# A change to a kernel

A Trainium2 kernel in raw Bass. Each change is traced through the code before it is run; then its result is given, and at the end why.

## The inputs

From the reference program:

~~~python
D_MODEL = 1024
BATCH = 1
SEQ = 256
DEPTH = 1
CONV_WIDTH = 512
CONV_K = 31
HGRN_HEADS = 4
HGRN_DK = 128
HGRN_DV = 128
HGRN_KW = HGRN_HEADS * HGRN_DK
HGRN_VW = HGRN_HEADS * HGRN_DV
CHUNK = 64
MEM_LEN = 256
XA_HEADS = 4
XA_HEAD_DIM = D_MODEL // XA_HEADS
N_GROUPS = 4
EXPERTS_PER_GROUP = 8
N_EXPERTS = N_GROUPS * EXPERTS_PER_GROUP
TOP_K = 2
D_FF = 512
EPS = 1e-6
ROUTER_BIAS_SCALE = 0.01
_COLS = (CONV_WIDTH, CONV_WIDTH, HGRN_KW, HGRN_KW, HGRN_VW, HGRN_VW, D_MODEL, D_MODEL)
IN_COLS = sum(_COLS)
SPLITS = [sum(_COLS[:i]) for i in range(1, len(_COLS))]
DEPTH_2 = 2
GRID_W = 64
CTX_LEN = 256
HEAD_DIM = 64
NA_HEADS = D_MODEL // 2 // HEAD_DIM
NA_WIN_ROWS = 8
NA_WIN_COLS = 16
DIFF_HEAD_DIM = 64
DIFF_V_DIM = 2 * DIFF_HEAD_DIM
DIFF_HEADS = D_MODEL // 2 // DIFF_V_DIM
NA_WIDTH = NA_HEADS * HEAD_DIM
DIFF_QK_WIDTH = DIFF_HEADS * 2 * DIFF_HEAD_DIM
DIFF_V_WIDTH = DIFF_HEADS * DIFF_V_DIM
ATTN_OUT_WIDTH = NA_WIDTH + DIFF_V_WIDTH
CONV_WIDTH_2 = 3
def setup_inputs(seed=0):
    out = dict(first_inputs(seed))
    for name, value in second_inputs(seed + 1).items():
        if name != "x":
            out[name + "_2"] = value
    return out
def setup_inputs(seed=0):
    import zlib
    import numpy as np
    out = dict(_drawn_inputs(seed))
    spreads = {}
    factors = {'norm_mix_g': 2.85,
     'conv_ln_b': 13.709,
     'hgrn_onorm_g': 5.743,
     'norm_xa_g': 8.0,
     'norm_mem_g': 3.864,
     'router_group_b': 64.0,
     'router_expert_b': 21.376,
     'na_rpb_2': 4.899,
     'conv_b': 8.0,
     'conv_ln_g': 8.0,
     'norm_ffn_g': 8.0}
    for name, (base, spread) in spreads.items():
        noise = np.random.default_rng([zlib.crc32(name.encode()), seed]).standard_normal(out[name].shape)
        drawn = base * np.exp(spread * noise) if base else spread * noise
        out[name] = jnp.asarray(drawn.astype(out[name].dtype))
    for name, factor in factors.items():
        out[name] = (out[name] * factor).astype(out[name].dtype)
    return out
~~~

## The kernel

This version passes the check below. Parts that the changes do not touch are left out, as marked.

~~~python
from contextlib import ExitStack
import concourse.bass as bass
from concourse import mybir
F32 = mybir.dt.float32
U32 = mybir.dt.uint32
I32 = mybir.dt.int32
F32R = mybir.dt.float32r
ALU = mybir.AluOpType
ACT = mybir.ActivationFunctionType
AX = mybir.AxisListType
P = 128
T = 256
TT = T // P
D = 1024
KC = D // P
CW = 512
CC = CW // P
TAPS = 31
CHUNK = 64
XH = 4
XD = D // XH
GROUPS, PER_GROUP = 4, 8
EXPERTS = GROUPS * PER_GROUP
FF = 512
PLACES = 64
# ... lines 26 to 32 left out
NAH, HD = 8, 64
DH = 4
GRID = 64
KEYS = 2 * T
EPS = 1e-6
LAM_INIT = 0.2
RING = 6
# ... lines 40 to 42 left out
BATCH = 4
TURNS = MOD_LEVELS // BATCH + VECTORS - MOD_LEVELS
def u_in(j):
    return 3 * min(j, MOD_IN) + max(j - MOD_IN, 0)
# ... lines 47 to 80 left out
R_MIX, R_XA, R_MEM, R_FFN = 0, 8, 16, 24
R_CONVB, R_LNG, R_LNB, R_LB, R_ONORM, R_SUBLN, R_NG2, R_C, R_CCTX, R_END = 32, 36, 40, 44, 52, 53, 54, 102, 110, 118
R2_TAPS, R2_END = 0, TAPS * CC
R3_MODB, R3_CONV2, R3_END = 0, 72, 96
R4_END = 72
SCRATCH = 14336
def program(nc, x_in, mem, norm_mix_g, w_in, conv_w, conv_b, conv_ln_g, conv_ln_b, conv_w_out, hgrn_lb_logits,
# ... lines 88 to 93 left out
    with ctx:
        def sb(name, shape, dt=F32):
            return ctx.enter_context(nc.sbuf_tensor(name, shape, dt))
        def sem(name):
            return ctx.enter_context(nc.semaphore(name))
        with ExitStack() as between:
            x_split, w_split, d_split, h_split = (
# ... lines 101 to 107 left out
        with ExitStack() as between:
            _, _, home_0, _, back_r, home_1, y_split = (
# ... lines 110 to 112 left out
        with ExitStack() as between:
            _, hi_r, _, ring_r, _, side_r, gate_r = (
# ... lines 115 to 117 left out
        ht = sb("ht", [P, KC, KEYS])
        scratch = sb("scratch", [P, SCRATCH])
        ring = sb("ring", [P, RING, UNIT])
        x = sb("x", [P, TT, D])
        side = sb("side", [P, 2, TT * D])
        cx = side[:, 0, :].rearrange("p (t d) -> p t d", t=TT)
        xn = side[:, 1, :].rearrange("p (t d) -> p t d", t=TT)
        gate_b = sb("gate_b", [P, D])
        mats = sb("mats", [P, 3, P])
        desc = sb("desc", [P, PER_GROUP + 4 * BATCH + KC])
        cols = sb("cols", [P, 4, P])
        means = sb("means", [P, 2, P])
# ... lines 130 to 140 left out
        mod_scale = sb("mod_scale", [P, 8, KC])
        silu_c = sb("silu_c", [P, KC, 32 + 2 * BATCH - 2])
        small = sb("small", [P, 96])
# ... lines 144 to 150 stand in the diff
        lo = ctx.enter_context(nc.psum_tensor("lo", [P, 4, 512], F32))
        hi = ctx.enter_context(nc.psum_tensor("hi", [P, 4, 512], F32))
        ident, flip8, rot = mats[:, 0, :], mats[:, 1, :], mats[:, 2, :]
        def part(at, *shape):
            n = 1
            for s in shape:
                n *= s
            v = scratch[:, at:at + n]
            if len(shape) == 1:
                return v
            if len(shape) == 2:
                return v.rearrange("p (a b) -> p a b", a=shape[0])
            return v.rearrange("p (a b c) -> p a b c", a=shape[0], b=shape[1])
# ... lines 164 to 170 left out
        unit_loaded = [sem(f"unit_loaded{s}") for s in range(RING)]
        unit_used = [sem(f"unit_used{s}") for s in range(RING)]
        x_loaded, mem_loaded, ctx_loaded = sem("x_loaded"), sem("mem_loaded"), sem("ctx_loaded")
        mats_loaded, rows_loaded, consts_loaded, bias_loaded = (sem(n + "_loaded") for n in ("mats", "rows", "consts", "bias"))
        gain_loaded, out_stored = sem("gain_loaded"), sem("out_stored")
        dve_chain, act_chain = sem("dve_chain"), sem("act_chain")
        set_up = sem("set_up")
        cols_turned, cols_ready = sem("cols_turned"), sem("cols_ready")
        col_math = sem("col_math")
        norm_sq, norm_std, norm_xn = sem("norm_sq"), sem("norm_std"), sem("norm_xn")
        norm_turned, norm_ready = sem("norm_turned"), sem("norm_ready")
        x_ready = sem("x_ready")
        def unit_of(n):
            return ring[:, n % RING, :]
        def as_cols(n):
            return unit_of(n).rearrange("p (k n) -> p k n", k=KC)
        def as_rows(n):
            return unit_of(n).rearrange("p (k n) -> p k n", k=4)
        def wait_unit(pe, n):
            pe.wait_ge(unit_loaded[n % RING], 32 * (n // RING + 1))
        def wait_used(eng, n):
            eng.wait_ge(unit_used[n % RING], n // RING + 1)
# ... lines 193 to 259 left out
        def early_weights(q):
            u, tile, a, d = early(q)
            home = (home_0, home_1)[q % 2][:].rearrange("p (k n) -> p k n", k=KC)
            if d is None and u < QUADS:
                n, h = U_QUADS + 15 * u + 5 * a, tile % 4
                w, rest = (v.rearrange("p (k n) -> p k n", k=KC)[:, :, h * P:h * P + P] for v in (unit_of(n), ring_r[:, n % RING, :]))
                return n, w, home, rest
            if d is None:
                n, h = up_unit(0, tile), tile % 2
                w, rest = (v.rearrange("p (a k n) -> p a k n", a=2, k=KC)[:, a, :, h * P:h * P + P] for v in (unit_of(n), ring_r[:, n % RING, :]))
                return n, w, home, rest
            n = down_units(0, u // 2)[u % 2]
            w, rest = (v.rearrange("p (k n) -> p k n", k=4)[:, :, 2 * d * P:2 * d * P + 2 * P] for v in (unit_of(n), ring_r[:, n % RING, :]))
            return n, w, home.rearrange("p k n -> p (k n)").rearrange("p (k n) -> p k n", k=4), rest
        def sg_of(tile):
            return (sg[:, 0], sg[:, 1], rstd_x, rstd_c)[tile % 4]
        def early_bank(q):
            _, tile, a, d = early(q)
            return hi[:, 2 + (q % 2 if d is None else d % 2), :].rearrange("p (e t) -> p e t", e=2)
        def x_sums(i, t):
            return 2 * TT + 1 + TT * (i - PAIRS) + t + 1
        def follows(q):
# ... lines 282 to 287 stand in the diff
            return n, as_cols(n)[:, :, (p % 4) * P:(p % 4 + 1) * P]
        def xa_rows(k):
            n = U_XV + k // 4
# ... lines 291 to 299 left out
        cg_sig, upad, acc = part(0, CC, T), part(1024, CC, 286), part(2168, CC, T)
        qT, kT, cum = part(3192, CC, T), part(4216, CC, T), part(5240, CC, T)
        eb = [part(6264, CC, T), part(0, CC, T)]
        qk = [part(7288, CC, T), part(1024, CC, T)]
        grT = part(8312, CC, T)
        vtok = side[:, 1, 0:TT * CW].rearrange("p (t n) -> p t n", t=TT)
        gcT, grT2 = part(9336, KC, T), part(11384, KC, T)
# ... lines 307 to 319 stand in the diff
        place, chosen, count = part(4608, TT, EXPERTS + 2), part(4736, TT, EXPERTS), part(4800, TT, EXPERTS)
        before_me, numbers = part(13440, P), part(13440 + P, PLACES)
        key, rank, spill, in_order = (part(4352 + EXPERTS * k, EXPERTS) for k in range(4))
        place_by, comb_by, tallied = part(4480, TT, EXPERTS), part(4544, TT, EXPERTS), part(3840, EXPERTS)
        above, taken, masked = part(8192, EXPERTS, EXPERTS), part(9216, EXPERTS, EXPERTS), part(10240, EXPERTS, EXPERTS)
        dn_w, dn_x = part(5120, UNIT), part(9216, KC, T)
        dn_sg, dn_h = part(11264, 4, T), part(12288, 4, T)
        def turn_of(m):
            return m // BATCH if m < MOD_LEVELS else MOD_LEVELS // BATCH + m - MOD_LEVELS
        def first_of(m):
            return m // BATCH * BATCH if m < MOD_LEVELS else m
        mrow = [(part(13440 + P + PLACES, 2 * T), tmp[:])[turn_of(m) % 2 if m < MOD_LEVELS else m % 2] for m in range(VECTORS)]
# ... lines 332 to 335 left out
        moe_gain = desc[:, PER_GROUP + 4 * BATCH:PER_GROUP + 4 * BATCH + KC]
# ... lines 337 to 345 left out
        UNITS = (("n", 0, 0), ("n", 0, 1), ("d", 0, 0), ("n", 1, 0), ("d", 0, 1), ("n", 1, 1), ("d", 1, 0), ("n", 2, 0),
                 ("d", 1, 1), ("n", 2, 1), ("d", 2, 0), ("d", 2, 1), ("d", 3, 0), ("d", 3, 1), ("n", 3, 0), ("n", 3, 1))
        APIECES = 24
        xw = part(8192, KC, 2 * T)
        def att_weights(q):
            n, i = U_ATT + q // 4, q % 4
            by_rows = q // 4 in (2, 5)
            w, rest = (v.rearrange("p (k n) -> p k n", k=KC) for v in (unit_of(n), ring_r[:, n % RING, :]))
            w, rest = (v[:, 2 * i:2 * i + 2, :] if by_rows else v[:, :, i * P:i * P + P] for v in (w, rest))
            home = gate_r[:] if q % 3 == 0 else side_r[:, 0, (q - 1) * D:q * D] if q < 3 else hi_r[:, (q % 3 - 1) * D:q % 3 * D]
            return w, home.rearrange("p (k n) -> p k n", k=2 if by_rows else KC), rest
        xT = x[:, :, :].rearrange("p t d -> p (t d)").rearrange("p (c t) -> p c t", c=KC)
# ... lines 358 to 363 stand in the diff
        rope_loaded = sem("rope_loaded")
        lev_diff, lev_exp, lev_qk, lev_s, lev_kept = (sem("lev_" + n) for n in ("diff", "exp", "qk", "s", "kept"))
        rms_sq, rms_ms, rms_std = (sem("rms_" + n) for n in ("sq", "ms", "std"))
        fm_turned, fm_copied, mix_mm, mix_math, cn_act = (sem(n) for n in ("fm_turned", "fm_copied", "mix_mm", "mix_math", "cn_act"))
        xa_q, xa_k, xa_v, xa_v1 = (sem("xa_" + n) for n in ("q", "k", "v", "v1"))
        sc_s, sc_nm, sc_e, sc_p, sc_t, sc_pt, sc_pv, sc_o = (sem("sc_" + n) for n in ("s", "nm", "e", "p", "t", "pt", "pv", "o"))
        rt_mm, rt_comb, rt_flag, act_in, act_out = (sem(n) for n in ("rt_mm", "rt_comb", "rt_flag", "act_in", "act_out"))
        ex_onehot, ex_weighted, ex_gathered, ex_hg, ex_sgd, ex_hd, ex_turned, ex_hTd, ex_back_turned, ex_back, ex_yd, ex_done = (
            sem("ex_" + n) for n in ("onehot", "weighted", "gathered", "hg", "sg", "h", "turned", "hT", "back_turned", "back", "y", "done"))
        dn_loaded, dn_gu, dn_sgd, dn_hd, dn_down, dn_added = (sem("dn_" + n) for n in ("loaded", "gu", "sg", "h", "down", "added"))
        moe_done, ex_wcol, ex_ylo = sem("moe_done"), sem("ex_wcol"), sem("ex_ylo")
        ex_order = sem("ex_order")
        wcol = small[:, 84:85]
        md_copied, md_turned, md_cols, md_scales = (sem("md_" + n) for n in ("copied", "turned", "cols", "scales"))
# ... lines 378 to 384 stand in the diff
        at_copied, at_rot, at_math = (sem("at_" + n) for n in ("copied", "rot", "math"))
        at_whi, at_wlo, at_wdone, at_xlo, at_half, at_rope, at_mhi, at_mlo = (
            sem("at_" + n) for n in ("whi", "wlo", "wdone", "xlo", "half", "rope", "mhi", "mlo"))
        na_bias = sem("na_bias")
        df_o, df_n = sem("df_o"), sem("df_n")
        cm_half, cm_out, cm_u, cm_tap, cm_v = (sem("cm_" + n) for n in ("half", "out", "u", "tap", "v"))
# ... lines 391 to 393 left out
        def _(sp):
            sp.dma_start(x[:], x_in[0].rearrange("(t p) d -> p t d", p=P)).then_inc(x_loaded, 16)
            for at, v in ((R_C, c_2), (R_MIX, norm_mix_g), (R_XA, norm_xa_g), (R_MEM, norm_mem_g), (R_FFN, norm_ffn_g),
# ... lines 397 to 400 left out
            def load(n, halves):
                if n >= RING:
                    sp.wait_ge(unit_used[n % RING], n // RING)
                for dst, src in halves():
                    sp.dma_start(dst, src).then_inc(unit_loaded[n % RING], 16)
# ... lines 406 to 497 left out
                sp.wait_ge(out_ready, 2 * t + 2)
                sp.dma_start(out[0, t * P:t * P + P, :], xn[:, t, :]).then_inc(out_stored, 16)
            sp.wait_ge(out_stored, 16 * TT)
# ... lines 501 to 514 stand in the diff
            pool.wait_ge(md_scales, 1)
            for dst, src in ((cos, k_rope[:, 0, :]), (sin, k_rope[:, 1, :])):
                pool.dma_start(dst, src).then_inc(rope_loaded, 16)
# ... lines 518 to 523 stand in the diff
                for r in range(2):
                    for a in range(T // GRID):
                        src = bass.AP(rpb_pad.tensor, (7 + a - 2 * t - r) * P, [[1, GRID], [15 * P, NAH], [1, GRID]])
# ... lines 527 to 532 stand in the diff
            def col(r, n=1, t=0):
                return cols[:, t, r:r + n]
            def norm_stats(r, src, turned=0, ready=None, squares=xn, halves=range(TT)):
                if 0 in halves:
                    link(act.activation(small[:, 82:83], eps[:], ACT.Sqrt))
                if turned:
                    act.wait_ge(norm_turned, turned)
                for t in halves:
                    if ready:
                        act.wait_ge(ready[0], TT * ready[1] - TT + t + 1)
                    act.activation(squares[:, t, :], src[:, t, :], ACT.Square, accum_out=ss[:, t:t + 1]).then_inc(norm_sq, 1)
                    act.wait_ge(norm_sq, TT * r + t + 1)
                    act.activation(std[:, t:t + 1], ss[:, t:t + 1], ACT.Sqrt, bias=eps[:], scale=1.0 / D).then_inc(norm_std, 1)
            def norm_out(i, off, scale, shift=None):
                for c in range(4, KC):
                    act.wait_ge(norm_turned, 4 * i + c // 2 + 1)
                    act.activation(ht[:, c, off:off + T] if off is not None else merged[:, c, :], hi[:, c // 2, (c % 2) * T:(c % 2 + 1) * T], ACT.Identity,
                                   scale=scale[:, c:c + 1], bias=shift[:, c:c + 1] if shift is not None else 0.0
                                   ).then_inc(norm_ready, 1)
# ... lines 552 to 554 left out
                act.dma_start(rows[at:at + s.shape[0], 0, :], s).then_inc(rows_loaded, 16)
            act.dma_start(rows[R_NG2:R_C, 0, :], norm_g_2.rearrange("l j (c p) -> (l j c) p", p=P)).then_inc(rows_loaded, 16)
            act.dma_start(rows[0:R2_END, 1, :], conv_w[0].rearrange("j (c p) -> (j c) p", p=P)).then_inc(rows_loaded, 16)
# ... lines 558 to 571 stand in the diff
            def mod_cols(m):
                act.wait_ge(md_turned, turn_of(m) + 1)
# ... lines 574 to 591 stand in the diff
                    mod_cols(BATCH - 1)
            for v in range(1, LEVELS + 4):
                if v <= LEVELS + 1:
                    act.wait_ge(lev_diff, v)
                    act.activation(eb[v % 2], eb[v % 2], ACT.Exp).then_inc(lev_exp, 1)
                if v == 1:
                    mod_copied(MOD_IN)
                elif v == 2:
# ... lines 600 to 602 left out
            act.activation(eb[0], acc, ACT.Square).then_inc(rms_sq, 1)
            mod_cols(MOD_LEVELS - 1)
            act.wait_ge(rms_ms, 1)
            act.activation(eb[1][:, 0, :], hi[:, 1, 0:T], ACT.Sqrt, bias=eps[:], scale=1.0).then_inc(rms_std, 1)
            act.wait_ge(mix_math, 2)
            for c in range(CC):
                act.activation(acc[:, c, :], acc[:, c, :], ACT.Silu, scale=col(R_LNG + c), bias=col(R_LNB + c)).then_inc(cn_act, 1)
            act.wait_ge(mix_mm, 2)
            act.activation(eb[0], hi[:, 2:4, :], ACT.Square).then_inc(rms_sq, 1)
            act.wait_ge(rms_ms, 2)
            link(act.activation(eb[0], hi[:, 0:2, :], ACT.Ln, bias=eps[:], scale=1.0))
            act.activation(eb[0], eb[0], ACT.Exp, scale=-0.5).then_inc(rms_std, 1)
# ... lines 615 to 617 left out
            def round_up(n, w, dst, step):
# ... lines 619 to 621 left out
                act.activation(dst, w, ACT.Copy).then_inc(gs_hi, 1)
# ... lines 623 to 717 left out
            def early_round(q):
                if q >= 2:
                    act.wait_ge(piece_done, q - 1)
                n, w, home, _ = early_weights(q)
# ... lines 722 to 726 left out
            def early_piece(q, ahead):
                _, tile, a, d = early(q)
# ... lines 729 to 781 left out
            def norm_hi(use, c, shift, dst, src):
                act.wait_ge(un_done, KC * use + c + 1)
                act.activation(dst, src, ACT.Identity, bias=shift[:, c:c + 1], scale=1.0).then_inc(xn_hi, 1)
            def hidden_hi(f, s):
                act.wait_ge(h_mul, FTILES * f + s + 1)
                act.activation(hs[:, s % 8, 0], ub[:, s % 2], ACT.Copy).then_inc(h_hi, 1)
            def up_tile(f, s):
# ... lines 789 to 791 left out
                act.activation(sg[:, s % 2], lo[:, 2 * (s % 2), T:2 * T], ACT.Copy).then_inc(g_half, 1)
                round_next(up_q(f, s, 0))
                act.wait_ge(g_sum, n + 1 - FTILES)
                act.activation(sg[:, s % 2], sg[:, s % 2], ACT.Silu).then_inc(g_silu, 1)
                round_next(up_q(f, s, 1))
# ... lines 797 to 812 stand in the diff
            def downs(f, p, use=None, meanwhile=None):
                for d in range(KC):
                    round_next(down_q(f, p, d))
# ... lines 816 to 822 left out
                elif use is not None:
# ... lines 824 to 832 left out
            def normed(use, shift):
                for c in range(KC):
                    norm_hi(use, c, shift, xs[:, c, 0], un[:, c])
# ... lines 836 to 839 left out
            for tile in range(EARLY_TILES, FTILES):
                act.wait_ge(piece_done, up_q(0, tile, 0) + 1)
                act.wait_ge(h_mul, tile - 1)
                act.activation(sg[:, tile % 2], lo[:, 2 * (tile % 2), 0:T], ACT.Silu).then_inc(g_silu, 1)
# ... lines 844 to 860 left out
            def att_round(q):
# ... lines 862 to 865 left out
                w, home, _ = att_weights(q)
# ... lines 867 to 906 left out
            def att_copy(i):
                kind, _, _ = UNITS[i]
# ... lines 909 to 953 left out
            for c in range(KC):
# ... lines 955 to 960 left out
                act.activation(vm[:, c], ub[:, c % 2], ACT.Copy, scale=col(R3_CONV2 + KC + c, 1, 2)).then_inc(cm_tap, 1)
# ... lines 962 to 980 left out
            act.activation(std[:], ss[:], ACT.Sqrt, bias=eps[:], scale=1.0 / D).then_inc(rms_std, 1)
        @block.tensor
        def _(pe):
            def mm(dst, lhsT, rhs, start=True, stop=True, **kw):
                return pe.matmul(dst, lhsT, rhs, start=start, stop=stop, **kw)
# ... lines 986 to 996 stand in the diff
                        ins = mm(dst(t), lhsT(k, t), as_cols(n)[:, k, :], k == 0, k == KC - 1)
                ins.then_inc(unit_used[n % RING], 1)
            def pair(ps, b):
                return lambda f: ps[:, b + f // 2, (f % 2) * T:(f % 2 + 1) * T]
            def norm(i):
                for t in range(TT):
                    pe.wait_ge(norm_xn, TT * i + t + 1)
                    for c in range(KC):
                        ins = pe.transpose(hi[:, c // 2, (c % 2) * T + t * P:(c % 2) * T + t * P + P], xn[:, t, c * P:c * P + P], ident)
                        if t == TT - 1 and c % 2:
# ... lines 1007 to 1014 stand in the diff
            pe.wait_ge(rows_loaded, 16 * 17)
            for t, n in enumerate((R_END, R2_END, R3_END, R4_END)):
# ... lines 1017 to 1023 stand in the diff
                q = m - first_of(m)
                if m >= MOD_LEVELS and j == 0:
                    pe.wait_ge(md_cols, turn_of(m - 4))
                n = u_mod(m) + j
                wait_unit(pe, n)
                for k in range(4):
                    for c in range(2):
                        for h in range(2):
                            g = 2 * h + k % 2
                            ins = mm(mbank[m][32 * g:32 * g + 32, c * T:c * T + T], silu_c[:, 4 * j + k, 2 * BATCH - 2 - 2 * q:2 * BATCH + 30 - 2 * q],
                                     as_rows(n)[:, k, c * 512 + h * T:c * 512 + h * T + T], q + j + c == 0 and k < 2, j == 1 and k >= 2,
                                     tile_position=(0, 32 * g), skip_group_check=True)
                ins.then_inc(unit_used[n % RING], 1)
# ... lines 1037 to 1039 left out
            def mod_turn(m):
                pe.wait_ge(md_copied, turn_of(m) + 1)
                n = m + 1 - first_of(m)
                turned = tbank[m][:, 0:2 * KC * n].rearrange("p (q v j h b) -> p j b q h v", q=n, v=2, j=2, h=2)
                for j in range(2):
# ... lines 1045 to 1060 stand in the diff
                    pe.wait_ge(consts_loaded, 16 * 8)
                if j == BATCH:
                    mod_turn(BATCH - 1)
            def blocks(b):
                return lambda h, t: lo[:, b + h // 2, (h % 2) * T + t * P:(h % 2) * T + t * P + P]
            pe.wait_ge(mix_fk, 1)
            pe.wait_ge(mix_gate, 3)
            for h in range(CC):
                for t in range(TT):
                    ins = mm(blocks(0)(h, t), kT[:, h, t * P:t * P + P], qT[:, h, t * P:t * P + P])
# ... lines 1071 to 1251 left out
            def scatter(i):
                for t in range(TT):
                    for h in range(2):
                        for a in range(2):
                            ins = mm(hi[:, 2 * t + h, :], back_r[:, t * P:t * P + P], y_split[:, a, h * 512:h * 512 + 512], i + a == 0, i == EX_TURNS - 1 and a == 1,
                                     skip_group_check=True)
# ... lines 1258 to 1301 left out
            def early_piece(q):
# ... lines 1303 to 1323 left out
                n, _, home, rest = early_weights(q)
                frees = q % 12 in (3, 7, 11)
                many = home.shape[1]
                for e in range(1 if d is None else 2):
                    dst, cut = early_bank(q)[:, e], slice(e * P, e * P + P)
                    for k in range(many):
                        rhs = xs[:, k] if d is None else hs[:, (4 * u + k) % 8]
                        last = k == many - 1
# ... lines 1332 to 1432 left out
            def step(q, dst, k, n, rhs):
                ins = mm(dst, wp[:, q % SLOTS, 0, k, :], rhs[:, k].rearrange("p a t -> p (a t)"), k == 0, False, skip_group_check=True)
                if k < len(freed(q)):
                    ins.then_inc(unit_used[freed(q)[k] % RING], 1)
# ... lines 1437 to 1451 left out
            def up_tile(f, s, use, stats):
# ... lines 1453 to 1459 left out
                else:
                    if s == 1 and stats is not None:
                        pe.wait_ge(sd_done, stats + 1)
                    for a in range(2):
# ... lines 1464 to 1473 stand in the diff
                piece(q + d, hi[:, d % 4, :], n, hs)
                if use is not None and d >= 2:
                    squared(use, d - 2)
            def first_two_downs(f, q, e, n):
                pe.wait_ge(h_lo, FTILES * f + FTILES - 1)
                pe.wait_ge(ev_done, e - 2)
# ... lines 1480 to 1486 left out
            def turn_out(d):
                pe.wait_ge(ev_done, E_FFN[4] + 2 * KC + d + 1)
# ... lines 1489 to 1562 left out
            def att_step(q, dst, k, tokens):
                _, home, rest = att_weights(q)
                xh, xl = (v[:, k].rearrange("p a t -> p (a t)")[:, 0:tokens] for v in (xs, hs))
# ... lines 1566 to 1578 left out
            def att_values(q, ps):
                pe.wait_ge(at_wlo, q + 1)
                _, home, rest = att_weights(q)
                for t in range(4):
                    for k in range(2):
                        c = q % 4 * 2 + k
                        xh, xl = (v[:, c, t // 2, t % 2 * P:t % 2 * P + P] for v in (xs, hs))
# ... lines 1586 to 1642 left out
            def att_turn(i):
                kind, _, _ = UNITS[i]
# ... lines 1645 to 1719 left out
        def _(dve):
            link = Link(dve, dve_chain)
            tt, ts, stt = dve.tensor_tensor, dve.tensor_scalar, dve.scalar_tensor_tensor
            def col(r, n=1, t=0):
                return cols[:, t, r:r + n]
# ... lines 1725 to 1727 left out
            def norm_rows(r, src):
                for t in range(TT):
                    rstd_of(r, t)
                    dst, rows_in = xn[:, t, :], src[:, t, :]
                    if r == 3:
                        dst, rows_in = dst.rearrange("q (c p) -> q p c", c=KC), rows_in.rearrange("q (p c) -> q p c", c=KC)
                    ts(dst, rows_in, rstd[:, t:t + 1], None, ALU.mult).then_inc(norm_xn, 1)
            def norm(i, r, src, off, scale, shift=None, meanwhile=None):
                norm_rows(r, src)
                if meanwhile:
                    meanwhile()
                for c in range(4):
                    dve.wait_ge(norm_turned, 4 * i + c // 2 + 1)
                    ps = hi[:, c // 2, (c % 2) * T:(c % 2 + 1) * T]
                    dst = ht[:, c, off:off + T] if off is not None else merged[:, c, :]
                    if shift is None:
                        ins = ts(dst, ps, scale[:, c:c + 1], None, ALU.mult)
                    else:
                        ins = ts(dst, ps, scale[:, c:c + 1], shift[:, c:c + 1], ALU.mult, ALU.add)
                    ins.then_inc(norm_ready, 1)
            def residual(n, dst, signal):
                for k in n:
                    wait_used(dve, k)
                for t in range(TT):
                    ps = hi[:, 2 * t:2 * t + 2, :].rearrange("p a n -> p (a n)")
                    tt(dst[:, t, :], ps, dst[:, t, :], ALU.add).then_inc(signal, 1)
            dve.memset(eps[:], EPS).then_inc(set_up, 1)
            dve.memset(means[:, 0, :], 1.0 / CW).then_inc(set_up, 1)
# ... lines 1756 to 1763 stand in the diff
                dve.tensor_copy(cols[:, t, 0:n], lo[:, 0, t * P:t * P + n]).then_inc(cols_ready, 1)
# ... lines 1765 to 1796 stand in the diff
            def diff(v):
                e = eb[v % 2]
                if v <= LEVELS:
                    c, o, half = halves(cum, v), halves(e, v), 1 << (v - 1)
                    edge = c[:, :, 0, half - 1:half].broadcast_to([P, CC * T // (2 * half), half])
                    link(tt(o[:, :, 0, :], edge, c[:, :, 0, :], ALU.subtract))
                    if v < LEVELS:
                        ins = tt(o[:, :, 1, :], c[:, :, 1, :], edge, ALU.subtract)
                    else:
                        ins = dve.tensor_copy(o[:, :, 1, :], c[:, :, 1, :])
                else:
                    def chunk(a, k):
                        return a[:, :, CHUNK * k:CHUNK * k + CHUNK]
                    def last(k):
# ... lines 1811 to 1819 left out
            def keep(v):
                dve.wait_ge(lev_s, v + 1)
                ps = lo[:, 2 * (v % 2):2 * (v % 2) + 2, :].rearrange("p a (b t s) -> p (a b) t s", b=2, t=TT)
                dve.copy_predicated(ST, masks[:, v, :].bitcast(U32).unsqueeze(1).unsqueeze(1).broadcast_to([P, CC, TT, P]), ps).then_inc(lev_kept, 1)
# ... lines 1824 to 1937 left out
            inside, hot1, hot2, rest = (part(4208 + 16 * k, TT, PER_GROUP) for k in range(4))
# ... lines 1939 to 2181 left out
            def normed(use, src, scale, shift, rstd_of_all, meanwhile=()):
                for c in range(KC + 1):
                    if c < KC:
                        scaled(un[:, c], src, c, scale, rstd_of_all)
                    if c in meanwhile:
                        rest_piece(meanwhile.index(c))
                    if c:
                        norm_lo(use, c - 1, shift)
# ... lines 2190 to 2432 left out
    masks = np.zeros((P, 8, P), f)
# ... lines 2434 to 2442 left out
    pair = np.arange(P) % HD // 2
# ... lines 2444 to 2448 left out
    desc = np.zeros((P, PER_GROUP + 4 * BATCH), f)
# ... lines 2450 to 2477 left out
~~~

## The check

Each version is built for the chip and then run in the instruction-level simulator with its race detector on. The run must end, and the outputs must be finite and agree with the reference within bounds. A version can fail by a data race, a semaphore race, a deadlock, NaN or inf, wrong values, a read of memory that it has not written, or a refusal by the build. The simulator fills memory that was never written with NaN and refuses most reads of bytes that still belong to an earlier tile. The race detector takes semaphore waits and drains, with what follows from them, as order. Queue order serves between TensorE's matmuls and transposes, except in the row-tile case below; on another engine it does not order a compute instruction's write after an earlier compute instruction's read, whatever the distance. It also counts as data races, when nothing orders them, two engines on one PSUM bank and 32-partition quadrant, reads included; two matmuls from different row tiles of one tiling mode into one bank and quadrant; and two Pool instructions in which different Q7 cores both read or both write the same 16 partitions, the cores being counted from each operand's start partition. A wait on an engine's compute instruction covers its earlier compute instructions. Most reads of SBUF or PSUM bytes last written under another tensor's name are refused, padding included.

## Change 1, to the kernel above

~~~diff
--- before.py
+++ after.py
@@ -144,7 +144,7 @@
         lbc = sb("lbc", [P, 2, CC])
         subln = sb("subln", [P, 1])
         zero = sb("zero", [P, 1])
-        masks = ht[:, :, T:T + P]
+        masks = side[:, 1, TT * CW:TT * D].rearrange("p (k n) -> p k n", k=KC)
         rows = tmp[:].rearrange("p (a b) -> p a b", b=P)
         cos, sin = silu_c[:].rearrange("p a b -> p (a b)")[:, 0:T], router_w[:].rearrange("p a b -> p (a b)")[:, 0:T]
         window, lam_in = tmp[:, 0:T], tmp[:, T:2 * T].rearrange("p (a b) -> p a b", a=4)
@@ -282,6 +282,14 @@
             return q < Q_ATTO or Q_ATTO + 4 <= q < Q_END
         def rows_of(n, i):
             return as_cols(n)[:, 2 * i:2 * i + 2, :].rearrange("p k n -> p (k n)")
+        IN_PIECES = 40
+        def in_weights(q):
+            n, i = u_in(q // 4), q % 4
+            by_rows = q // 4 == 4
+            w, rest = (v.rearrange("p (k n) -> p k n", k=KC) for v in (unit_of(n), ring_r[:, n % RING, :]))
+            w, rest = (v[:, 2 * i:2 * i + 2, :] if by_rows else v[:, :, i * P:i * P + P] for v in (w, rest))
+            home = (gate_r[:], side_r[:, 0, 0:D], side_r[:, 0, D:2 * D])[q % 3]
+            return w, home.rearrange("p (k n) -> p k n", k=2 if by_rows else KC), rest
         XA_COLS, XA_ROWS = 16, 16
         def cols_of(p):
             n = U_XQ + p // 4
@@ -307,13 +315,14 @@
         ST = ht[:, 0:CC, 0:T].rearrange("p h (t s) -> p h t s", t=TT)
         S01 = ht[:, CC:CC + 2, 0:T].rearrange("p a (b s) -> p a b s", b=2)
         oN = part(4216, CC, T)
-        reset = gate_b[:]
+        reset = part(0, CC * T)
         merged = side[:, 1, :].rearrange("p (c t) -> p c t", c=KC)
         LEVELS = 7
         xq, xk, xv = part(4096, KC, T), part(6144, KC, T), part(0, TT, D)
         xp, xpt, xo = part(2048, XH, TT, T), part(12 * D, 2, 2, T), part(4096, KC, T)
         sg, ub, sq = part(12288, 2, T), part(12800, 2, T), part(13312, 2, T)
         rstd_x, rstd_c = part(13824, T), part(14080, T)
+        first_squares, ADDS = sg[:, 0], KC - 2
         lg = part(4096, TT, GROUPS + EXPERTS)
         hg, onehot, weighted = part(0, KC, 2 * PLACES), part(1024, TT, 2, PLACES), part(1280, TT, 2, PLACES)
         ex_sg, ex_h, ex_hT, summed = part(1536, FF), tmp[:], part(2048, 4, 2 * PLACES), part(3584, T)
@@ -358,6 +367,7 @@
         cT = side[:, 0, :].rearrange("p (c t) -> p c t", c=KC)
         un = vm = merged
         u0 = ht[:, :, T:2 * T]
+        in_hi, in_lo, in_done, in_xlo = (sem("in_" + n) for n in ("hi", "lo", "done", "xlo"))
         mix_u = sem("mix_u")
         mix_cg, mix_q, mix_f, mix_v, mix_g, mix_gate = (sem("mix_" + n) for n in ("cg", "q", "f", "v", "g", "gate"))
         mix_fk, mix_ln_f, mix_scan, conv_step = (sem(n) for n in ("mix_fk", "mix_ln_f", "mix_scan", "conv_step"))
@@ -378,7 +388,7 @@
         ffn_gu, ffn_dn = sem("ffn_gu"), sem("ffn_dn")
         piece_hi, piece_lo, piece_done = (sem("piece_" + n) for n in ("hi", "lo", "done"))
         g_half, g_sum, g_silu, u_sum, h_mul, h_hi, h_lo = (sem(n) for n in ("g_half", "g_sum", "g_silu", "u_sum", "h_mul", "h_hi", "h_lo"))
-        ev_half, ev_done, sq_done, st_done, sd_done, rs_done = (sem(n) for n in ("ev_half", "ev_done", "sq_done", "st_done", "sd_done", "rs_done"))
+        ev_half, ev_done, sq_done, st_done, sd_done, rs_done, add_done = (sem(n) for n in ("ev_half", "ev_done", "sq_done", "st_done", "sd_done", "rs_done", "add_done"))
         un_done, xn_hi, xn_lo = sem("un_done"), sem("xn_hi"), sem("xn_lo")
         xg_ready, fin_sq, out_ready = (sem(n) for n in ("xg_ready", "fin_sq", "out_ready"))
         xs_hi, xs_lo, gs_hi, gs_lo, ds_hi, ds_lo = (sem(n) for n in ("xs_hi", "xs_lo", "gs_hi", "gs_lo", "ds_hi", "ds_lo"))
@@ -501,14 +511,16 @@
         @block.gpsimd
         def _(pool):
             pool.wait_ge(rows_loaded, 16 * 17)
-            for dst, src in ((masks, k_masks), (desc[:, 0:PER_GROUP + 4 * BATCH], k_desc), (moe_gain, norm_ffn_g[0].rearrange("(p c) -> p c", p=P)), (scratch[:, 13440:13440 + P + PLACES], k_rank)):
+            for dst, src in ((desc[:, 0:PER_GROUP + 4 * BATCH], k_desc), (moe_gain, norm_ffn_g[0].rearrange("(p c) -> p c", p=P)), (scratch[:, 13440:13440 + P + PLACES], k_rank)):
                 pool.dma_start(dst, src).then_inc(consts_loaded, 16)
-            pool.dma_start(cx, mem[0].rearrange("(t p) d -> p t d", p=P)).then_inc(mem_loaded, 16)
             pool.dma_start(router_w[:, :, 0:GROUPS], router_group_w[0].rearrange("(p k) n -> p k n", p=P)).then_inc(consts_loaded, 16)
             pool.dma_start(router_w[:, :, GROUPS:], router_expert_w[0].rearrange("(p k) n -> p k n", p=P)).then_inc(consts_loaded, 16)
             pool.dma_start(router_b[:, 0:GROUPS], router_group_b[0].partition_broadcast(P)).then_inc(consts_loaded, 16)
             pool.dma_start(router_b[:, GROUPS:], router_expert_b[0].partition_broadcast(P)).then_inc(consts_loaded, 16)
-            pool.wait_ge(mix_scan, 1)
+            pool.wait_ge(norm_turned, 4)
+            pool.dma_start(masks, k_masks).then_inc(consts_loaded, 16)
+            pool.wait_ge(in_done, IN_PIECES)
+            pool.dma_start(cx, mem[0].rearrange("(t p) d -> p t d", p=P)).then_inc(mem_loaded, 16)
             pool.dma_start(gate_b[:], final_norm_g.partition_broadcast(P)).then_inc(gain_loaded, 16)
             pool.wait_ge(norm_xn, 6)
             pool.dma_start(cx, ctx_2[0].rearrange("(t p) d -> p t d", p=P)).then_inc(ctx_loaded, 16)
@@ -518,6 +530,17 @@
             pool.wait_ge(ex_turned, EX_TURNS)
             for dst, src in ((window, k_window), (lam_in, diff_lambda_2[0].partition_broadcast(P))):
                 pool.dma_start(dst, src).then_inc(rope_loaded, 16)
+            def squares_added(use):
+                for d in range(1, KC - 1):
+                    pool.wait_ge(sq_done, KC * use + d + 1)
+                    n = ADDS * use + d - 1
+                    if d > 1:
+                        pool.wait_ge(add_done, n)
+                    elif use:
+                        pool.wait_ge(st_done, 2 * use)
+                    pool.tensor_tensor(first_squares, sq[:, 0] if d == 1 else first_squares, sq[:, d % 2], ALU.add).then_inc(add_done, 1)
+            squares_added(0)
+            squares_added(1)
             pool.wait_ge(at_wdone, 3)
             pool.wait_ge(at_xlo, 2 * KC)
             for t in range(TT):
@@ -527,6 +550,8 @@
                         pool.dma_start(bias[GRID * r:GRID * r + GRID, t::2, GRID * a:GRID * a + GRID], src).then_inc(bias_loaded, 16)
             pool.wait_ge(at_wdone, APIECES)
             pool.dma_start(gate_b[:], final_g_2.partition_broadcast(P)).then_inc(gain_loaded, 16)
+            for use in range(2, 6):
+                squares_added(use)
         @block.scalar
         def _(act):
             link = Link(act, act_chain)
@@ -558,14 +583,26 @@
             act.dma_start(rows[0:R3_CONV2, 2, :], mod_b_2[0].rearrange("(c p) -> c p", p=P)).then_inc(rows_loaded, 16)
             act.dma_start(rows[R3_CONV2:R3_END, 2, :], conv_w_2[0].rearrange("j (c p) -> (j c) p", p=P)).then_inc(rows_loaded, 16)
             act.dma_start(rows[0:R4_END, 3, :], mod_b_2[1].rearrange("(c p) -> c p", p=P)).then_inc(rows_loaded, 16)
+            def in_round(q):
+                if q % 4 == 0:
+                    wait_unit(act, u_in(q // 4))
+                if q >= 3:
+                    act.wait_ge(in_done, q - 2)
+                w, home, _ = in_weights(q)
+                act.activation(home, w, ACT.Copy).then_inc(in_hi, 1)
             act.wait_ge(set_up, 5)
             act.wait_ge(x_loaded, 16)
             norm_stats(0, x, 0)
+            in_round(0)
             act.wait_ge(cols_ready, 5)
+            for c in range(KC):
+                act.wait_ge(norm_turned, c // 2 + 1)
+                act.activation(x_split[:, 0, c], hi[:, c // 2, (c % 2) * T:(c % 2 + 1) * T], ACT.Identity, scale=col(R_MIX + c)).then_inc(norm_ready, 1)
+            in_round(1)
+            in_round(2)
             act.activation(silu_c[:, :, 2 * BATCH - 2], col(R_C, KC), ACT.Silu).then_inc(col_math, 1)
             act.activation(silu_c[:, :, 2 * BATCH - 1], col(R_CCTX, KC), ACT.Silu).then_inc(col_math, 1)
             act.activation(lbc[:, 0, :], small[:, 0:CC], ACT.Sigmoid).then_inc(col_math, 1)
-            norm_out(0, 0, col(R_MIX, KC))
             def mod_copied(m):
                 wait_used(act, u_mod(m) + 1)
                 act.activation(mrow[m], mbank[m], ACT.Copy).then_inc(md_copied, 1)
@@ -574,18 +611,22 @@
                 at = 2 * KC * first_of(m)
                 act.activation(mod[:].rearrange("p l m v c -> p (l m v c)")[:, at:2 * KC * (m + 1)], tbank[m][:, 0:2 * KC * (m + 1) - at], ACT.Copy).then_inc(md_cols, 1)
             for j in range(10):
+                for q in range(4 * j + 3, min(4 * j + 6, IN_PIECES)):
+                    in_round(q)
                 if j in (1, 2, 3, 5):
                     src, dst, fun, done = {1: (lo[:, 2:4, :], cg_sig, ACT.Sigmoid, mix_cg), 2: (lo[:, 0:2, :], qT, ACT.Silu, mix_q),
                                            3: (lo[:, 2:4, :], cum, ACT.Sigmoid, mix_f), 5: (lo[:, 2:4, :], grT, ACT.Silu, mix_g)}[j]
-                    wait_used(act, u_in(j))
+                    act.wait_ge(in_done, 4 * j + 4)
                     act.activation(dst, src, fun).then_inc(done, 1)
                 elif j == 4:
                     act.wait_ge(mix_fk, 1)
                     act.activation(eb[0], qk[0], ACT.Ln).then_inc(mix_ln_f, 1)
                 elif j >= 6:
-                    wait_used(act, u_in(j))
+                    act.wait_ge(in_done, 4 * j + 4)
                     dst = (gcT if j < 8 else grT2)[:, 4 * (j % 2):4 * (j % 2) + 4, :]
                     act.activation(dst, lo[:, 2 * (j % 2):2 * (j % 2) + 2, :], ACT.Sigmoid).then_inc(mix_gate, 1)
+                if 4 * j + 6 < IN_PIECES:
+                    in_round(4 * j + 6)
                 if j == BATCH - 1:
                     mod_copied(j)
                 if j == BATCH + 1:
@@ -797,16 +838,18 @@
                 if s not in EARLY:
                     hidden_hi(f, s)
             def squares(use, d, e):
-                n = KC * use + d
                 act.wait_ge(ev_done, e + d + 1)
-                if n >= 2:
-                    act.wait_ge(st_done, n - 1)
+                if d >= 2:
+                    act.wait_ge(add_done, ADDS * use + max(1, d - 2))
+                elif use:
+                    act.wait_ge(add_done, ADDS * use)
+                    act.wait_ge(st_done, 2 * use)
                 src = cT if use == 0 else xT
                 act.activation(sq[:, d % 2], src[:, d], ACT.Square).then_inc(sq_done, 1)
                 if d == KC - 2:
                     link(act.activation(small[:, 82:83], eps[:], ACT.Sqrt))
             def deviation(use):
-                act.wait_ge(st_done, KC * (use + 1))
+                act.wait_ge(st_done, 2 * (use + 1))
                 if use:
                     act.wait_ge(rs_done, use)
                 act.activation(rstd_x if use else rstd_c, lo[:, 3, 0:T], ACT.Sqrt, bias=eps[:], scale=P / D).then_inc(sd_done, 1)
@@ -986,11 +1029,30 @@
             def keep_busy(bank, n):
                 for _ in range(n):
                     mm(bank[:, 0:3 * P], ident, mats[:].rearrange("p a n -> p (a n)"), skip_group_check=True)
-            def to_features(n, dst, rhs, chunks, last=True):
-                for f in range(4):
-                    for k in range(chunks):
-                        ins = mm(dst(f), as_cols(n)[:, k, f * P:f * P + P], rhs(k), k == 0, k == chunks - 1)
-                ins.then_inc(unit_used[n % RING], 1)
+            def in_features(q, dst):
+                _, home, rest = in_weights(q)
+                for k in range(KC):
+                    if q == 0:
+                        pe.wait_ge(in_xlo, k + 1)
+                    xh, xl = (x_split[:, a, k, :] for a in range(2))
+                    ins = mm(dst, rest[:, k, :], xh, k == 0, False, skip_group_check=True)
+                    if q % 4 == 3 and k == KC - 1:
+                        ins.then_inc(unit_used[u_in(q // 4) % RING], 1)
+                    mm(dst, home[:, k, :], xh, False, False, skip_group_check=True)
+                    ins = mm(dst, home[:, k, :], xl, False, k == KC - 1, skip_group_check=True)
+                ins.then_inc(in_done, 1)
+            def in_rows(q):
+                _, home, rest = in_weights(q)
+                for t in range(TT):
+                    for k in range(2):
+                        c = q % 4 * 2 + k
+                        xh, xl = (x_split[:, a, c, t * P:t * P + P] for a in range(2))
+                        ins = mm(lo[:, t, :], xh, rest[:, k, :], c == 0, False, skip_group_check=True)
+                        if q % 4 == 3 and t + k == TT:
+                            ins.then_inc(unit_used[u_in(q // 4) % RING], 1)
+                        mm(lo[:, t, :], xh, home[:, k, :], False, False, skip_group_check=True)
+                        ins = mm(lo[:, t, :], xl, home[:, k, :], False, c == KC - 1, skip_group_check=True)
+                ins.then_inc(in_done, 1)
             def to_rows(n, dst, lhsT, tiles=TT):
                 for t in range(tiles):
                     for k in range(KC):
@@ -1007,8 +1069,6 @@
                             ins.then_inc(norm_turned, 1)
             def normed(i):
                 pe.wait_ge(norm_ready, KC * (i + 1))
-            def ht_all(k):
-                return ht[:, k, 0:T]
             def ht_tile(k, t):
                 return ht[:, k, t * P:t * P + P]
             pe.wait_ge(mats_loaded, 16)
@@ -1017,7 +1077,6 @@
                 ins = pe.transpose(lo[:, 0, t * P:t * P + n], rows[0:n, t, :], ident[0:n, 0:n])
             ins.then_inc(cols_turned, 1)
             norm(0)
-            normed(0)
             pe.wait_ge(cols_ready, 4)
             before = [None, None, (mix_u, 1), (mix_cg, 1), (mix_q, 1), (mix_f, 1), (mix_v, 1), (mix_g, 1), (mix_gate, 1), (mix_gate, 2)]
             def mod_unit(m, j):
@@ -1045,16 +1104,17 @@
                     for b in range(2):
                         ins = mm(turned[:, j, b], mrow[m][:, j * T + b * P:j * T + b * P + P], fold[:, 0:4 * n])
                 ins.then_inc(md_turned, 1)
-            pe.wait_ge(col_math, 2)
             for j in range(10):
-                n = u_in(j)
-                wait_unit(pe, n)
                 if before[j]:
                     pe.wait_ge(*before[j])
-                if j == 4:
-                    to_rows(n, lambda t: lo[:, t, :], ht_tile)
-                else:
-                    to_features(n, pair(lo, 2 * (j % 2)), ht_all, KC)
+                for q in range(4 * j, 4 * j + 4):
+                    pe.wait_ge(in_lo, q + 1)
+                    if j == 4:
+                        in_rows(q)
+                    else:
+                        in_features(q, pair(lo, 2 * (j % 2))(q % 4))
+                if j == 0:
+                    pe.wait_ge(col_math, 2)
                 if j < MOD_IN:
                     mod_product(j)
                 if j == 1:
@@ -1464,10 +1524,13 @@
                         if s + a > 1:
                             piece(up_q(f, s, a), lo[:, 2 * (s % 2) + a, :], KC, xs)
             def squared(use, d):
+                if d == KC - 2:
+                    pe.wait_ge(add_done, ADDS * (use + 1))
+                    mm(lo[:, 3, 0:T], means[:, 1, :], first_squares, True, False, skip_group_check=True).then_inc(st_done, 1)
                 if d == KC - 1:
                     keep_busy(lo[:, 0], 2)
-                pe.wait_ge(sq_done, KC * use + d + 1)
-                mm(lo[:, 3, 0:T], means[:, 1, :], sq[:, d % 2], d == 0, d == KC - 1, skip_group_check=True).then_inc(st_done, 1)
+                    pe.wait_ge(sq_done, KC * use + d + 1)
+                    mm(lo[:, 3, 0:T], means[:, 1, :], sq[:, d % 2], False, True, skip_group_check=True).then_inc(st_done, 1)
             def down(q, e, d, n, use):
                 if e + d >= 4:
                     pe.wait_ge(ev_done, e + d - 3)
@@ -1756,8 +1819,6 @@
             dve.memset(means[:, 1, :], 1.0 / P).then_inc(set_up, 1)
             dve.memset(silu_c[:], 0.0).then_inc(set_up, 1)
             dve.memset(upad[:, :, 0:TAPS - 1], 0.0).then_inc(set_up, 1)
-            link(dve.memset(reset, 1.0))
-            link(dve.memset(gate_b[:, 0::CHUNK], 0.0))
             link(dve.memset(zero[:], 0.0))
             dve.wait_ge(cols_turned, 1)
             for t, n in enumerate((R_END, R2_END, R3_END, R4_END)):
@@ -1765,32 +1826,67 @@
             dve.wait_ge(cols_ready, 4)
             tt(small[:, 0:CC], col(R_LB, CC), col(R_LB + CC, CC), ALU.subtract).then_inc(cols_ready, 1)
             link(ts(subln[:], col(R_SUBLN), 1.0 - LAM_INIT, None, ALU.mult))
-            norm(0, 0, x, 0, col(R_MIX, KC))
+            def in_rest(q):
+                dve.wait_ge(in_hi, q + 1)
+                w, home, rest = in_weights(q)
+                tt(rest, w, home.bitcast(F32), ALU.subtract).then_inc(in_lo, 1)
+            taps_done = [0]
+            def conv_tap():
+                j = taps_done[0]
+                taps_done[0] += 1
+                for c in range(CC if j < TAPS else 0):
+                    if j == 0:
+                        ins = ts(acc[:, c, :], upad[:, c, 0:T], col(R2_TAPS + c, 1, 1), col(R_CONVB + c), ALU.mult, ALU.add)
+                    else:
+                        dve.wait_ge(conv_step, j * CC + c + 1 - CC)
+                        ins = stt(acc[:, c, :], upad[:, c, j:j + T], col(R2_TAPS + j * CC + c, 1, 1), acc[:, c, :], ALU.mult, ALU.add)
+                    ins.then_inc(conv_step, 1)
+            norm_rows(0, x)
+            in_rest(0)
+            for c in range(KC):
+                dve.wait_ge(norm_ready, c + 1)
+                ps = hi[:, c // 2, (c % 2) * T:(c % 2 + 1) * T]
+                stt(x_split[:, 1, c], ps, col(R_MIX + c), x_split[:, 0, c].bitcast(F32), ALU.mult, ALU.subtract).then_inc(in_xlo, 1)
+            in_rest(1)
+            in_rest(2)
             dve.wait_ge(col_math, 3)
             link(ts(lbc[:, 1, :], lbc[:, 0, :], -1.0, 1.0, ALU.mult, ALU.add))
-            dve.wait_ge(mix_cg, 1)
-            wait_used(dve, u_in(0))
-            tt(upad[:, :, TAPS - 1:TAPS - 1 + T], lo[:, 0:2, :].rearrange("p a (b t) -> p (a b) t", b=2), cg_sig, ALU.mult).then_inc(mix_u, 1)
-            dve.wait_ge(mix_f, 1)
-            for c in range(CC):
-                link(ts(qk[0][:, c, :], cum[:, c, :], lbc[:, 1, c:c + 1], lbc[:, 0, c:c + 1], ALU.mult, ALU.add))
-            ts(kT, qk[0], -1.0, 1.0, ALU.mult, ALU.add).then_inc(mix_fk, 1)
-            wait_used(dve, u_in(4))
-            dve.tensor_copy(vtok, lo[:, 0:2, :]).then_inc(mix_v, 1)
-            dve.wait_ge(mix_ln_f, 1)
-            dve.wait_ge(mix_fk, 1)
-            dve.tensor_tensor_scan(cum.rearrange("p a b -> p (a b)"), reset, eb[0].rearrange("p a b -> p (a b)"), 0.0, ALU.mult, ALU.add
-                                   ).then_inc(mix_scan, 1)
-            dve.wait_ge(mix_u, 1)
-            for c in range(CC):
-                ts(acc[:, c, :], upad[:, c, 0:T], col(R2_TAPS + c, 1, 1), col(R_CONVB + c), ALU.mult, ALU.add).then_inc(conv_step, 1)
-            with dve.Fori(1, TAPS) as j:
-                for c in range(CC):
-                    dve.wait_ge(conv_step, j * CC + (c + 1 - CC))
-                    stt(acc[:, c, :], upad[:, c, bass.ds(j, T)], cols[:, 1, bass.ds(j * CC + c, 1)], acc[:, c, :], ALU.mult, ALU.add
-                        ).then_inc(conv_step, 1)
+            for j in range(10):
+                for q in range(4 * j + 3, min(4 * j + 6, IN_PIECES)):
+                    in_rest(q)
+                    if j >= 2:
+                        conv_tap()
+                if j == 1:
+                    dve.wait_ge(mix_cg, 1)
+                    dve.wait_ge(in_done, 4)
+                    tt(upad[:, :, TAPS - 1:TAPS - 1 + T], lo[:, 0:2, :].rearrange("p a (b t) -> p (a b) t", b=2), cg_sig, ALU.mult).then_inc(mix_u, 1)
+                elif j == 3:
+                    dve.wait_ge(mix_f, 1)
+                    for c in range(CC):
+                        link(ts(qk[0][:, c, :], cum[:, c, :], lbc[:, 1, c:c + 1], lbc[:, 0, c:c + 1], ALU.mult, ALU.add))
+                    ts(kT, qk[0], -1.0, 1.0, ALU.mult, ALU.add).then_inc(mix_fk, 1)
+                elif j == 4:
+                    dve.wait_ge(in_done, 20)
+                    dve.tensor_copy(vtok, lo[:, 0:2, :]).then_inc(mix_v, 1)
+                if 4 * j + 6 < IN_PIECES:
+                    in_rest(4 * j + 6)
+                if j == 1:
+                    dve.wait_ge(mix_u, 1)
+                    link(dve.memset(reset, 1.0))
+                    link(dve.memset(reset[:, 0::CHUNK], 0.0))
+                if j == 4:
+                    dve.wait_ge(mix_ln_f, 1)
+                    dve.wait_ge(mix_fk, 1)
+                    dve.tensor_tensor_scan(cum.rearrange("p a b -> p (a b)"), reset, eb[0].rearrange("p a b -> p (a b)"), 0.0, ALU.mult, ALU.add
+                                           ).then_inc(mix_scan, 1)
+                if j:
+                    conv_tap()
+                if j in (2, 5, 6):
+                    conv_tap()
+            while taps_done[0] < TAPS:
+                conv_tap()
             dve.wait_ge(mix_scan, 1)
-            wait_used(dve, u_in(9))
+            dve.wait_ge(in_done, IN_PIECES)
             link(dve.memset(ST, 0.0))
             def halves(a, v):
                 return a.rearrange("p h t -> p (h t)").rearrange("p (n a l) -> p n a l", a=2, l=1 << (v - 1))
~~~

### Trace

1. The hunks.
- `masks` moves from `ht` to `side[:, 1, 1024:2048]`.
- `in_weights`: 40 pieces, homes in `gate_r` and `side_r[:, 0]`, rest in `ring_r`.
- `reset` moves to `part(0, 1024)`, shared with `cg_sig` and `eb[1]`.
- `first_squares = sg[:, 0]` (scratch 12288 to 12544), `ADDS = 6`.
- New semaphores `in_hi`, `in_lo`, `in_done`, `in_xlo`, `add_done`.
- Pool: `masks` load after `norm_turned` 4, `cx` and `gate_b` loads after `in_done` 40, new `squares_added`.
- ScalarE: `in_round`, `x_split[:, 0]` read from `hi` for all eight c, new waits in `squares` and `deviation`.
- TensorE: `in_features`, `in_rows`, `squared` with two matmuls per use.
- VectorE: `in_rest`, `x_split[:, 1]` from `hi`, unrolled `conv_tap`, `reset` memsets moved.

2. First norm, banks of `hi`. Chunks 2b and 2b+1 share bank b, on all 128 partitions. ScalarE loop: `act.wait_ge(norm_turned, c // 2 + 1)`, then a read of `hi[:, c // 2, ...]`, `.then_inc(norm_ready, 1)`. VectorE loop: `dve.wait_ge(norm_ready, c + 1)`, then `stt` reads the same `ps`.
- c = 0: VectorE waits for `norm_ready` 1, which ScalarE's c = 0 gives, and reads `hi[:, 0, 0:256]`.
- ScalarE's c = 1 reads `hi[:, 0, 256:512]` after waiting only for `norm_turned` 1, already met.
- VectorE's c = 0 waits for 1, not 2, so it is not ordered after ScalarE's c = 1. ScalarE's c = 1 waits on nothing from VectorE's `stt`. `cols_ready` 5 and `in_round(0)` precede that `stt`, and `in_xlo` is awaited only by TensorE.
- c = 1: VectorE waits for 2, after both ScalarE reads of bank 0, while ScalarE's c = 2 is in bank 1. This trip is clean.
- c = 2, 4, 6 repeat the c = 0 pattern in banks 1, 2, 3.

The removed code kept the engines apart: VectorE took `range(4)`, banks 0 and 1, and `norm_out` took `range(4, KC)`, banks 2 and 3. The Trainium skill, page "PSUM — Partial Sum Buffer", states that a ScalarE read and a VectorE read of one bank and quadrant collide even on disjoint columns. The check counts reads too. So two engines read bank 0 with no order between them: a data race, missing its order on every schedule.

3. Could something stop the run before step 2? At build: `in_round` copies `w` from `ring` into a `home`, and `in_rest` writes `rest` through `ring_r`. The dtypes of `gate_r`, `side_r`, `ring_r` and `x_split` are in left-out lines. Shapes: column pieces are [128, 8, 128], 1024 elements, equal to D. Row pieces are [128, 2, 512], also 1024. `in_rows` writes 512 columns to `lo[:, t, :]`, one bank. Each `stt` has at most one PSUM tensor input. The Pool `tensor_tensor` has only scratch operands in SBUF. No printed operand is illegal.

4. Early order. VectorE runs `norm_rows(0, x)`, then `in_rest(0)`, which waits for `in_hi` 1. ScalarE's `in_round(0)` waits only for unit 0 to load. TensorE's `norm(0)` needs `norm_xn` 1 and 2, given before `in_rest(0)`. `cols_ready` 5 is given earlier on VectorE. No cycle blocks the way to the loops of step 2. Home 0 is `gate_r`. The memsets of `gate_b` are gone, and the `gate_b` load now waits for `in_done` 40, so those bytes have no earlier writer among the printed lines.

5. Home rotation. For q = 3, ScalarE waits for `in_done` 1, piece 0 finished, and rewrites home 0. VectorE's read of home 0 in `in_rest(0)` precedes `in_lo` 1, which TensorE awaited before piece 0. For q = 39 it waits for 37, meaning piece 36, and 36 % 3 = 39 % 3 = 0. `unit_used` fires on the last matmul reading `rest`, at q % 4 = 3, after `in_lo` q + 1. In `in_rows`, `t + k == TT` holds at t = 1, k = 1, the last read of `rest`. The reload of the slot is therefore ordered.

6. Piece loop, deadlock. ScalarE at j rounds 4j+3 to 4j+5, needing `in_done` up to 4j+3. It then waits for 4j+4, piece 4j+3, whose `in_lo` VectorE gives in its own trip j. At j = 1 TensorE's pieces 4 to 7 have no `before`. `mix_cg` follows `in_done` 8, `mix_u` follows that, and TensorE's j = 2 waits for it. VectorE's `in_rest(10)` comes after `mix_u`, and `in_round(10)` needs `in_done` 8, already met. At j = 4 ScalarE waits for `mix_fk`, given in VectorE's j = 3. `col_math` 2 is awaited after piece 3. The Silu activations follow `in_round(2)` and need nothing from TensorE. These waits all resolve. The `mod_product` lines are partly left out.

7. `reset`. The memset follows `dve.wait_ge(mix_u, 1)`, so the read of `cg_sig` is complete. `diff(1)` writes `eb[1]` after `dve.wait_ge(mix_scan, 1)`, which covers the scan's read.

8. `conv_tap`. Calls number 1 at j = 1, 3 each for j = 2 to 8 and 1 at j = 9 from the inner loop (22), 8 more from `if j` for j = 2 to 9, and 3 extra: 34. Calls past 31 run `range(0)`. The first call follows the `mix_u` wait. Tap 1, c = 0 waits for `conv_step` 1, and tap 30, c = 3 waits for 120. Both name the previous tap of that c.

9. `masks`. The bytes are `xn[:, 1, :]`. `norm_turned` 4 covers TensorE's transposes and, through `norm_xn`, the earlier writes. `vtok` uses columns 0 to 1024, disjoint. `consts_loaded` counts 3 + 4 + 1 = 8 loads, matching `16 * 8`. The reads of `masks` in `keep` against later `merged` writes depend on left-out lines.

10. Squares. Pool d = 1 adds `sq[:, 0]` and `sq[:, 1]`, giving `add_done` 1. ScalarE d = 2 and d = 3 wait for 1, and d = 7 waits for 5, the add at d = 5 that read `sq[:, 1]`. TensorE takes the sum at 6, then `sq[:, 1]`. `st_done` rises by 2 per use, matching `deviation`. `first_squares` shares bytes with `sg[:, 0]`, which `up_tile` writes. The ordering there rests on left-out lines, and it comes far later than step 2.

11. Weighing. Step 2 is the earliest fault and holds on every schedule: VectorE's read at c = 0 and ScalarE's read at c = 1 meet in bank 0 of `hi` unordered, in the first norm. The aliasing of `sg[:, 0]` is only possible and later. A build refusal finds no support in the printed lines. The forecast is a data race by PSUM bank conflict.

Verdict before the run: it fails with a data race (chance of passing: 4 in 100).

### Result

The version failed with a data race.

~~~text
PsumBankConflict: PSUM bank conflict (core 0): DVE READ(hi) and the earlier Activation READ(hi) both use PSUM bank 4, partitions 0-31, and nothing orders them: the earlier instruction is Activation instruction #17 and engine DVE is only synchronized with Activation instructions through #16.
Prior Instruction I-1554 : ACT Activation wait:S[norm_turned]>=1 out=[dt.float32r@x_split_set+256:[[4096, 128], [1, 256]]] in=[dt.float32@hi_set+256:[[2048, 128], [1, 256]], 0, dt.float32@cols_set+1:[[512, 128], [1, 1]], 0] func=ActivationFunctionType.Identity  update:S[norm_ready]++1
Current Instruction I-17278 : DVE TensorScalarPtr wait:S[norm_ready]>=1 out=[dt.float32r@x_split_set+2048:[[4096, 128], [1, 256]]] in=[dt.float32@hi_set:[[2048, 128], [1, 256]], dt.float32@cols_set:[[512, 128], [1, 1]], dt.float32@x_split_set:[[4096, 128], [1, 256]]] op0=AluOpType.mult reverse0=False op1=AluOpType.subtract reverse1=False apply_transpose=False is_tensor_scalar_addr=False is_scalar_tensor_tensor=True is_tensor_tensor_scan=False negate_second_output=False  update:S[in_xlo]++1
~~~

## Trying a fix

Step 2 found this. DVE's I-17278 is the c = 0 `stt`, waiting for `norm_ready` 1 (Activation #16). ACT's I-1554 is instruction #17, c = 1, at `hi_set+256`. Bank 4 is bank 0 of `hi`. VectorE must wait for both reads of each bank: `norm_ready` 2, 4, 6, 8.

~~~diff
--- before.py
+++ after.py
@@ -1845,5 +1845,5 @@
             in_rest(0)
             for c in range(KC):
-                dve.wait_ge(norm_ready, c + 1)
+                dve.wait_ge(norm_ready, c // 2 * 2 + 2)
                 ps = hi[:, c // 2, (c % 2) * T:(c % 2 + 1) * T]
                 stt(x_split[:, 1, c], ps, col(R_MIX + c), x_split[:, 0, c].bitcast(F32), ALU.mult, ALU.subtract).then_inc(in_xlo, 1)
~~~

For chunks 2b and 2b+1 VectorE now waits for `norm_ready` 2b + 2, so ScalarE has finished with bank b and never reads it again in this norm. ScalarE gives all eight counts without waiting for `in_xlo`, so no cycle arises, and TensorE still waits for `in_xlo` 8 during piece 0. The chief risk is a hidden later fault, in the moved `masks` or in `first_squares` over `sg[:, 0]`, which rest on left-out lines. Passing is somewhat more likely than not. Chance of passing: 66 in 100.

The patched version passed the check.

The run confirms the one-line cure: the changed program passes, and nothing later shows, the moved `masks` and `first_squares` over `sg[:, 0]` included; it was not run on a chip. The only order added is VectorE's wait, on even chunks, for ScalarE's second read of the bank. That gives up the overlap inside a bank and no part of the change. The forecast marked as such what rested on left-out lines.

## Why change 1 failed

The rule comes from the Trainium skill, page "PSUM — Partial Sum Buffer": two engines may not use one bank and quadrant at once, reads and disjoint columns included. Before the change the split protected these reads: VectorE took `range(4)`, ScalarE `range(4, KC)`, so no bank was read by both. By that page a chip is harmed when the reads overlap: status 1004 and wrong read data (not run).

The trace in hindsight. Step 2 decided it and named the reported pair. Steps 3 (dtypes), 6 (`mod_product`), 9 (`masks` against `merged`) and 10 (`first_squares` against `up_tile`) rested on left-out lines. The result shows that the build accepts the operands of step 3. The patched version differs in one wait only, so it keeps the sharing of `sg[:, 0]` and the moved `masks`, and the check raises nothing there or on the waits of step 6. That settles these doubts for the simulator, not for the chip.

To carry over. When a change makes two engines access the same PSUM tensor chunk by chunk, map the chunks to banks. Check that each access of one engine is ordered, before or after, against every access of the other to that bank and quadrant, not just the matching chunk. Where the leader does not wait for the follower, the follower's wait value must cover all of the leader's accesses there.
